# A change to a kernel

A Trainium2 kernel in raw Bass. Each change is traced through the code before it is run; then its result is given, and at the end why.

## The inputs

From the reference program:

~~~python
D_MODEL = 1024
BATCH = 1
SEQ = 512
DEPTH = 2
N_EVEN = (DEPTH + 1) // 2
N_ODD = DEPTH // 2
DN_ALPHA = (2 * DEPTH) ** 0.25
DN_BETA = (8 * DEPTH) ** -0.25
LN_EPS = 1e-5
RWKV_WIDTH = D_MODEL // 2
RWKV_HEAD_DIM = 64
RWKV_HEADS = RWKV_WIDTH // RWKV_HEAD_DIM
W_LORA = 64
A_LORA = 64
G_LORA = 128
RWKV_GN_EPS = 64e-5
RWKV_COLS = 3 * RWKV_WIDTH + W_LORA + A_LORA + G_LORA
RWKV_SPLITS = [RWKV_WIDTH, 2 * RWKV_WIDTH, 3 * RWKV_WIDTH, 3 * RWKV_WIDTH + W_LORA, 3 * RWKV_WIDTH + W_LORA + A_LORA]
LRU_WIDTH = D_MODEL // 2
LRU_BLOCKS = 8
LRU_BLOCK = LRU_WIDTH // LRU_BLOCKS
LRU_C = 8.0
LRU_CONV = 4
EVEN_IN = RWKV_COLS + 2 * LRU_WIDTH
EVEN_MIX = RWKV_WIDTH + LRU_WIDTH
CONF_WIDTH = D_MODEL // 2
CONF_CONV = 31
SSM_INNER = D_MODEL
SSM_HEAD_DIM = 64
SSM_HEADS = SSM_INNER // SSM_HEAD_DIM
SSM_GROUPS = 2
SSM_HEADS_PER_GROUP = SSM_HEADS // SSM_GROUPS
SSM_STATE = 128
SSM_CONV = 4
SSM_CHUNK = 128
SSM_XBC = SSM_INNER + 2 * SSM_GROUPS * SSM_STATE
N_MEM = 256
~~~

The reference program's inputs, by name, type and shape:

~~~text
x: float32 [1, 512, 1024]
mem: float32 [1, 256, 1024]
ev_w_in: float32 [1, 1024, 2816]
ev_mu: float32 [1, 1792]
ev_w0: float32 [1, 512]
ev_w2: float32 [1, 64, 512]
ev_a0: float32 [1, 512]
ev_a2: float32 [1, 64, 512]
ev_g2: float32 [1, 128, 512]
ev_k_k: float32 [1, 512]
ev_k_a: float32 [1, 512]
ev_r_k: float32 [1, 8, 64]
ev_gn_g: float32 [1, 512]
ev_gn_b: float32 [1, 512]
ev_lru_conv_w: float32 [1, 4, 512]
ev_lru_conv_b: float32 [1, 512]
ev_lru_wa: float32 [1, 8, 64, 64]
ev_lru_ba: float32 [1, 512]
ev_lru_wx: float32 [1, 8, 64, 64]
ev_lru_bx: float32 [1, 512]
ev_lru_lam: float32 [1, 512]
ev_w_out: float32 [1, 1024, 1024]
od_w_in: float32 [1, 1024, 3600]
od_cf_conv_w: float32 [1, 31, 512]
od_cf_conv_b: float32 [1, 512]
od_cf_ln_g: float32 [1, 512]
od_cf_ln_b: float32 [1, 512]
od_ssm_conv_w: float32 [1, 4, 1536]
od_ssm_conv_b: float32 [1, 1536]
od_dt_bias: float32 [1, 16]
od_a_log: float32 [1, 16]
od_d_skip: float32 [1, 16]
od_ssm_norm_g: float32 [1, 1024]
od_w_out: float32 [1, 1536, 1024]
xa_wq: float32 [2, 1024, 1024]
xa_wk: float32 [2, 1024, 1024]
xa_wv: float32 [2, 1024, 1024]
xa_wo: float32 [2, 1024, 1024]
ffn_w1: float32 [2, 1024, 4096]
ffn_w2: float32 [2, 4096, 1024]
ln_mix_g: float32 [2, 1024]
ln_mix_b: float32 [2, 1024]
ln_mem_g: float32 [2, 1024]
ln_mem_b: float32 [2, 1024]
ln_ffn_g: float32 [2, 1024]
ln_ffn_b: float32 [2, 1024]
~~~

## The kernel

This version passes the check below. Parts that the changes do not touch are left out, as marked.

~~~python
from collections import deque
from contextlib import ExitStack
import concourse.bass as bass
from concourse import mybir
F32 = mybir.dt.float32
F32R = mybir.dt.float32r
ALU = mybir.AluOpType
ACT = mybir.ActivationFunctionType
AX_X = mybir.AxisListType.X
P = 128
T = 512
D = 1024
KD = D // P
NT = T // P
# ... lines 15 to 72 left out
for _name, _count in STREAM:
    _down = _name.startswith("down")
    for _i in range(_count):
# ... lines 76 to 78 left out
        _slot = min(range(_slots), key=lambda n: -1 if _used[n] is None else _used[n])
# ... lines 80 to 95 left out
def made_ahead(c):
    n = c + 1
    while n < N_CHUNKS and (SLOT_PREV[n] is None or SLOT_PREV[n] < c):
# ... lines 99 to 192 left out
def build(nc, x_tok, x_feat, mem_feat, weights, vectors, lora, lru_w, ln_rows, out):
    with ExitStack() as ctx:
        base = (nc.sbuf_base + 31) // 32 * 32
        place = {"at": base}
        def sb(name, shape, dt=F32, at=None):
# ... lines 198 to 200 left out
            if at is None:
# ... lines 202 to 394 left out
        def of(stg, suffix, n):
            return S(FAMILY[stg] + suffix), BEFORE[stg] + n
        def made(kind, n):
            return S("mixer_mm"), MADE[kind][n - 1]
        def out_sem(stg, n):
            return of(stg, "_out", RELEASED.get((stg, n), n))
# ... lines 401 to 412 left out
        def _(sp):
# ... lines 414 to 424 left out
            for c in PLAIN[2:]:
                if RAW_PREV[c] is not None:
# ... lines 427 to 449 left out
                if c == FIRST["in1"] + 8:
                    sp.wait_ge(*of("lnt0_2", "_mm", KD))
# ... lines 452 to 626 left out
        def _(pe):
# ... lines 628 to 1155 left out
            def attention(l):
# ... lines 1157 to 1162 left out
                def scores(hp, first, last):
                    for t in range(first, last):
                        o = take(f"s{l}", 4 * hp + t)
                        tok = slice(t * P, t * P + P)
                        for q in range(2):
                            hd = 2 * hp + q
                            pe.wait_ge(*of(f"q{l}", "_out", 2 * hd + 2))
# ... lines 1170 to 1187 left out
                def values(hp, q, first=0, last=2):
# ... lines 1189 to 1191 left out
                    pe.wait_ge(*of(f"pt{l}_{hp}", "_hi", 4))
# ... lines 1193 to 1205 left out
                feature_major(f"q{l}", 8, act_hi, act_lo, T, ready_hi=lambda k: of(f"lnt{l}_0", "_hi", k + 1),
                              ready_lo=lambda k: of(f"lnt{l}_0", "_out", k + 1),
# ... lines 1208 to 1220 left out
                token_major(f"wo{l}", NT, KD, act_hi, act_lo, ready=lambda k: of(f"pv{l}_{k // 4}", "_out", k % 4 + 1),
                            by_token=True)
            def seven_products(l, q):
                stg, d = f"down{l}_{q}", QUARTERS * l + q
                for j, (_, _, pair, after) in enumerate(PRODUCTS):
                    first = BANK_PAIR[pair]
                    if after is None:
                        o = [take(stg, first + t) for t in range(2)]
                    else:
                        pe.wait_ge(*of(stg, "_out", 2 * after + 2))
# ... lines 1231 to 1233 left out
                    def product(k, t, a, w):
                        return pe.matmul(o[t][:], a[:, k, t * P:t * P + P],
                                         w(c0 + k // 2)[:, k % 2 * HALF:k % 2 * HALF + HALF],
                                         start=(after is None and k == 0 and a is x_high and w == hi_slot),
# ... lines 1238 to 1275 left out
            def mlp(l):
                for q in range(QUARTERS):
                    feature_major(f"up{l}_{q}", 8, act_hi, act_lo, T,
                                  ready_hi=(lambda k: of(f"lnt{l}_1", "_hi", k + 1)) if q == 0 else None,
                                  ready_lo=lambda k: of(f"lnt{l}_1", "_out", k + 1),
# ... lines 1281 to 1287 left out
            for l in range(2):
                if l == 0:
                    even_mixer()
                else:
                    feature_major("in1", 29, act_hi, act_lo, T, ready_hi=lambda k: of("lnt0_2", "_hi", k + 1),
                                  ready_lo=lambda k: of("lnt0_2", "_out", k + 1),
# ... lines 1294 to 1310 left out
        def _(act):
# ... lines 1312 to 1322 left out
            def split(upto):
                while n_split[0] < min(upto, N_CHUNKS):
# ... lines 1325 to 1334 left out
                    if SLOT_PREV[c] is not None:
# ... lines 1336 to 1346 left out
            def copy_hi(stg, i, dst, n=T):
                done(act.activation(dst, bank(stg, i)[:, 0:n], ACT.Copy), FAMILY[stg] + "_hi")
# ... lines 1349 to 1537 left out
            def feature_hi(l, which, k):
                stg = f"lnt{l}_{which}"
                c = 8 * (3 * l + which) + k
                act.wait_ge(*of(stg, "_mm", k + 1))
                done(act.activation(act_hi[:, k], bank(stg, k)[:], ACT.Identity, bias=V("lnb", c), scale=V("lng", c)),
                     "lnt_hi")
                if k % 2:
                    if k > 1:
                        act.wait_ge(*of(stg, "_out", k - 1))
# ... lines 1547 to 1555 left out
            def attention(l):
# ... lines 1557 to 1580 left out
                def probs_hi(hp, first, last):
                    for t in range(first, last):
                        act.wait_ge(*of(f"pt{l}_{hp}", "_mm", t + 1))
                        done(act.activation(act_hi[:, 4 + 4 * hp:8 + 4 * hp, t * P:t * P + P],
                                            bank(f"pt{l}_{hp}", t)[:].rearrange("p (a t) -> p a t", a=4), ACT.Copy), "pt_hi")
                def values_hi(hp, first, last):
                    for n in range(first, last):
                        act.wait_ge(*of(f"pv{l}_{hp}", "_mm", n + 1))
# ... lines 1589 to 1820 left out
        def _(dve):
# ... lines 1822 to 2057 left out
                for q in range(2):
                    i, at = output_at(m, q)
                    done(tt(oall[:, m].rearrange("p (j q v) -> p q j v", q=2, v=RD)[:, q], heads(bank("ro", i)[:, at]),
                            bc(var.rearrange("p (j q) -> p q j", q=2)[:, q], RD), MUL), "ro_out")
            lru_lo(0)
            for m in range(2):
                group_variance(m)
            lru_lo(1)
            for m in range(2):
                group_scale(m)
            group_variance(2)
            lru_lo(2)
            group_variance(3)
            for m in range(2, 4):
                group_scale(m)
            lru_lo(3)
            for jj in range(4):
                y_ = p0[:, jj, PAD:PW]
                dve.wait_ge(*made("rback", jj + 1))
                if jj == 0:
                    dve.wait_ge(S("r_bias"), 4)
                done(stt(y_, bank("rback", jj)[:], V("gng", jj), BON[jj // 2][:, jj % 2], MUL, ADD), "rback_out")
                if jj == 0:
                    dve.wait_ge(S("rg_out"), 4)
                done(tt(y_, y_, RG[jj], MUL), "r_mix")
                if jj:
                    dve.wait_ge(S("mix_hi"), 4 + jj)
                    done(tt(act_lo[:, 3 + jj], p0[:, jj - 1, PAD:PW], f(act_hi[:, 3 + jj]), SUB), "mix_lo")
            dve.wait_ge(S("mix_hi"), 8)
            done(tt(act_lo[:, 7], p0[:, 3, PAD:PW], f(act_hi[:, 7]), SUB), "mix_lo")
            split(FIRST["out0"] + 1 + W_SLOTS)
            done(dve.tensor_copy(small[:, 255:256], small[:, 254:255]), "mix_done")
            n_rows = [0]
            def scale_rows(n, t):
                l, which = divmod(n, 3)
                dve.wait_ge(*of(f"lnt{l}_{which}", "_mm", 8))
                dve.wait_ge(S("gb_in"), 16 * (n + 1))
                step(tt(h[:, t], h[:, t], gb[:, 0], MUL))
            def shift_rows(n, t):
                done(tt(h[:, t], h[:, t], gb[:, 1], ADD), "h_ready")
            def normalise(n, t):
                row, mean, scale = h[:, t], lnmv[:, t, 0:1], lnsd[:, t:t + 1]
                if n == 5:
                    parts = [slice(half * HALF, half * HALF + HALF) for half in range(2)]
                    dve.wait_ge(S("gain_in"), 4)
                    if t == 0:
                        dve.wait_ge(S("ln_std"), NT * n + 1)
                        step(dve.reciprocal(scale, scale))
                        done(stt(lnmv[:, t, 1:2], mean, -1.0, scale, MUL, MUL), "ln_shift")
                        return
                    if t < NT - 1:
                        for half, part in enumerate(parts):
                            step(stt(row[:, part], row[:, part], mean, bank("gain", half)[:], SUB, MUL))
                        dve.wait_ge(S("ln_std"), NT * n + t + 1)
                        done(dve.reciprocal(scale, scale), "ln_shift")
                        return
                    for half, part in enumerate(parts):
                        step(stt(row[:, part], row[:, part], mean, bank("gain", half)[:], SUB, MUL))
                        if half == 0:
                            dve.wait_ge(S("ln_std"), NT * n + t + 1)
                            step(dve.reciprocal(scale, scale))
                        done(stt(row[:, part], row[:, part], scale, bank("gain", 2 + half)[:], MUL, ADD), "out_rows")
                    return
                dve.wait_ge(S("ln_std"), NT * n + t + 1)
                step(dve.reciprocal(scale, scale))
                if t in LN_ORDER[n % 3][:2]:
                    done(stt(lnmv[:, t, 1:2], mean, -1.0, scale, MUL, MUL), "ln_shift")
                else:
                    for part in (slice(0, HALF), slice(HALF, D)):
                        done(dve.tensor_scalar(row[:, part], row[:, part], mean, scale, SUB, MUL), "ln_last")
            def residual(stg, half, first, final=None):
                cols = slice(half * HALF, half * HALF + HALF)
                for t in range(NT):
                    if t < NT - 1:
                        n_rows[0] += 1
                        dve.wait_ge(S("tokens_mm"), n_rows[0])
                    else:
                        dve.wait_ge(S("chunk_done"), FIRST[stg] + (half + 1) * dict(STREAM)[stg] // 2)
                    if first:
                        ins = stt(h[:, t, cols], h[:, t, cols], ALPHA, bank(stg, half * NT + t)[:], MUL, ADD)
                    else:
                        ins = tt(h[:, t, cols], h[:, t, cols], bank(stg, half * NT + t)[:], ADD)
                    done(ins, FAMILY[stg] + "_out")
                    if final is not None:
                        step(dve.bn_stats(lnst[:, t, 6 * half:6 * half + 6], h[:, t, cols]))
                        if half:
                            done(dve.bn_aggr(lnmv[:, t], lnst[:, t]), "ln_var")
                            if final == 5:
                                normalise(final, t)
                            elif t or final % 3:
                                normalise_after(final, t)
            def normalise_after(n, t):
                k = f"k{n // 3}"
                if n % 3:
                    for u in ((), (0, 1), (2,), (3,))[t]:
                        normalise(n, u)
                    return
                if t < 3:
                    normalise(n, t - 1)
                if t == 2:
                    split(FIRST[k] + W_SLOTS)
                if t == 3:
                    split(FIRST[k] + 1 + W_SLOTS)
                    normalise(n, 2)
                    split(FIRST[k] + 2 + W_SLOTS)
                    normalise(n, 3)
            ln_n = [0]
# ... lines 2165 to 2177 stand in the diff
                n8 = 8 * MEM
                done(tt(aux_lo[:].rearrange("p a t -> p (a t)")[:, 0:n8], stage[:].rearrange("p a t -> p (a t)")[:, 0:n8],
                        f(aux_hi[:].rearrange("p a t -> p (a t)")[:, 0:n8]), SUB), "mem_split")
            def attention(l):
                split(FIRST[f"k{l}"] + W_SLOTS)
                for i in range(8):
                    chunk(f"k{l}", i)
                    dve.wait_ge(*of(f"k{l}", "_hi", i + 1))
                    done(tt(k_lo[:, i], bank(f"k{l}", i)[:, 0:MEM], f(k_hi[:, i]), SUB), "k_out")
                for half in range(2):
                    for i in range(4):
                        for k in range(4 * half + i + (half + i > 0), min(4 * half + i + 2, KD)):
                            feature_lo(l, 0, k)
                        chunk(f"v{l}", 4 * half + i)
                    n_rows[0] += 1
                    for m in range(2):
                        cols = slice(half * HALF, half * HALF + HALF)
                        dve.wait_ge(*of(f"v{l}", "_hi", 2 * half + m + 1))
                        done(tt(v_lo[:, m, cols], bank(f"v{l}", 2 * half + m)[:], f(v_hi[:, m, cols]), SUB), "v_out")
                def row_max(n):
                    dve.wait_ge(*of(f"s{l}", "_mm", n + 1))
                    step(dve.tensor_reduce(small[:, 160 + 2 * n:162 + 2 * n],
                                           bank(f"s{l}", n)[:].rearrange("p (q m) -> p q m", q=2), AX_X, ALU.max))
                    done(dve.tensor_scalar(small[:, 128 + 2 * n:130 + 2 * n], small[:, 160 + 2 * n:162 + 2 * n],
                                           -1.0 / 16, None, MUL), "p_max")
                def inverse_sums(first, last):
                    for n in range(first, last):
                        dve.wait_ge(*of(f"s{l}", "_out", n + 1))
                        done(dve.reciprocal(small[:, 176 + 2 * n:178 + 2 * n], small[:, 144 + 2 * n:146 + 2 * n]),
                             "p_inverse")
                def probs_lo(hp, first, last):
                    for t in range(first, last):
                        dve.wait_ge(*of(f"pt{l}_{hp}", "_hi", t + 1))
                        dst = slice(t * P, t * P + P)
                        at = slice(4 + 4 * hp, 8 + 4 * hp)
                        done(tt(act_lo[:, at, dst], bank(f"pt{l}_{hp}", t)[:].rearrange("p (a t) -> p a t", a=4),
                                f(act_hi[:, at, dst]), SUB), "pt_out")
                def values_lo(hp, first, last):
                    for n in range(first, last):
                        dve.wait_ge(*of(f"pv{l}_{hp}", "_hi", n + 1))
                        i = 4 * hp + n
                        done(tt(act_lo[:, i], bank(f"pv{l}_{hp}", n)[:], f(act_hi[:, i]), SUB), "pv_out")
                for i in range(8):
                    chunk(f"q{l}", i)
                    dve.wait_ge(*of(f"q{l}", "_hi", i + 1))
                    done(tt(aux_lo[:, i], bank(f"q{l}", i)[:], f(aux_hi[:, i]), SUB), "q_out")
                    if i == 5:
                        row_max(0)
                        row_max(1)
                    if i == 6:
                        inverse_sums(0, 2)
                        row_max(2)
                        row_max(3)
                inverse_sums(2, 4)
                probs_lo(0, 0, 2)
                row_max(4)
                row_max(5)
                row_max(6)
                inverse_sums(4, 5)
                probs_lo(0, 2, 4)
                inverse_sums(5, 6)
                row_max(7)
                inverse_sums(6, 7)
                split(FIRST[f"wo{l}"] + W_SLOTS)
                inverse_sums(7, 8)
                last_probs = stage[:, 7].rearrange("p (q m) -> p q m", q=2)
                done(tt(last_probs, last_probs, bc(small[:, 190:192], MEM), MUL), "p_inverse")
                values_lo(0, 0, 2)
                probs_lo(1, 0, 2)
                probs_lo(1, 2, 4)
                values_lo(0, 2, 4)
                values_lo(1, 0, 4)
                for half in range(2):
                    for i in range(4 - half):
                        (chunk if i < 3 - half else ahead)(f"wo{l}", 4 * half + i)
                        if half == 0:
                            scale_rows(3 * l, i)
                            shift_rows(3 * l, i)
# ... lines 2256 to 2262 stand in the diff
                    terms = {"t3": (("b22", "b12"), SUB, None), "t2": (("b11",), ADD, "t3"), "t1": (("b12", "b11"), SUB, None),
                             "t4": (("b21",), SUB, "t2")}[name]
                    for block in terms[0]:
                        dve.wait_ge(*block_in(block, d))
                    first = b_block(terms[0][0], m)
                    second = T_OPERAND[terms[2]][:, m] if terms[2] else b_block(terms[0][1], m)
                    done(tt(T_OPERAND[name][:, m], first, second, terms[1]), "t_sum")
                def operand_lo(d, j):
                    n = 7 * d + j
                    dve.wait_ge(*operand_ready("hi", n + 1))
                    high, low = operand_at(n)
                    done(tt(low, A_OPERAND[PRODUCTS[j][0]], f(high), SUB), "x_split")
                def add_product(q, j):
                    stg, d = f"down{l}_{q}", QUARTERS * l + q
                    rows, half = ADDED_TO[j]
                    cols = slice(half * HALF, half * HALF + HALF)
                    for n in range(2):
                        t = 2 * (1 - rows) + n
                        if n == 0:
                            dve.wait_ge(S("down_mm"), 7 * d + j + 1)
                        else:
                            dve.wait_ge(S("chunk_done"), FIRST[stg] + 2 * j + 2)
                        o = bank(stg, BANK_PAIR[PRODUCTS[j][2]] + n)[:]
                        if q == 0 and ADDED_TO.index((rows, half)) == j:
                            ins = stt(h[:, t, cols], h[:, t, cols], ALPHA, o, MUL, ADD)
                        else:
                            ins = tt(h[:, t, cols], h[:, t, cols], o, ADD)
                        done(ins, "down_out")
                        if q == QUARTERS - 1 and j >= 3:
                            step(dve.bn_stats(lnst[:, t, 6 * half:6 * half + 6], h[:, t, cols]))
                            if j >= 5:
                                done(dve.bn_aggr(lnmv[:, t], lnst[:, t]), "ln_var")
                                for u in ((), (0, 1), (2,) if l else (), (3,) if l else (2, 3))[t]:
                                    normalise(3 * l + 2, u)
                def rows(t):
                    scale_rows(3 * l + 1, t)
                    shift_rows(3 * l + 1, t)
                for q in range(QUARTERS):
                    up, down, d = f"up{l}_{q}", f"down{l}_{q}", QUARTERS * l + q
                    for i in range(8):
                        if i == 0 and q:
                            add_product(q - 1, 6)
                        if q == 0 and i == 1:
                            rows(2)
                        split(made_ahead(FIRST[up] + i))
                        if 1 <= i < 4:
                            for m in range(2):
                                block_sum(d, T_ORDER[i - 1], m)
                        if i == 4:
                            dve.wait_ge(*of(up, "_out", 4))
                            done(tt(s3[:], a_block(0, 0), a_block(1, 0), SUB), "s_sum")
                            operand_lo(d, 0)
                        if i == 6:
                            for m in range(2):
                                block_sum(d, "t4", m)
                            operand_lo(d, 1)
                            if q == 0:
                                rows(1)
                        if q == 0 and i == 5:
                            rows(3)
                            rows(0)
                    for j in range(7):
                        if j:
                            add_product(q, j - 1)
                        last = q == QUARTERS - 1
                        if 1 <= j < 6 - last:
                            operand_lo(d, j + 1)
                        if last and j == 4:
                            operand_lo(d, 6)
                        if j == 0:
                            dve.wait_ge(*of(up, "_out", 8))
                            done(tt(a_block(1, 0), a_block(1, 0), a_block(1, 1), ADD), "s_sum")
                            done(tt(a_block(0, 0), a_block(1, 0), a_block(0, 0), SUB), "s_sum")
                        for m in range(2):
                            if not last or j < 5:
                                split(made_ahead(FIRST[down] + 2 * j + m))
                        if j == 3:
                            done(tt(a_block(0, 1), a_block(0, 1), a_block(0, 0), SUB), "s_sum")
                add_product(QUARTERS - 1, 6)
                if l == 0:
                    split(FIRST["in1"] + 1)
            dve.wait_ge(S("h_moved"), 16)
            for half in range(2):
                for i in range(4):
                    (chunk if i < 3 else ahead)("out0", 4 * half + i)
                    if half and i == 0:
                        memory(0)
                residual("out0", half, True, 0)
            attention(0)
# ... lines 2352 to 2358 stand in the diff
                    j, k = divmod(n, DVE_TAPS)
                    k += POOL_TAPS + 1
                    at = CP - (CONF_TAPS - 1) + k
                    acc = bank("cacc", j)[:]
                    dve.wait_ge(S("c_first"), j + 1)
                    step(stt(acc, cu[:, j, at:at + T], V("ccw", 4 * k + j), acc, MUL, ADD))
            def conf_sum(j):
                dve.wait_ge(S("pool_add"), (POOL_TAPS - 1) * (j + 1))
                done(tt(cacc[:, j], bank("cacc", j)[:], cacc2[:, j % 2], ADD), "cacc_out")
            def ssd_conv(m):
                x_, d_ = bank("xbc", m), sconv[:, m % 2]
                dve.wait_ge(S("s_first"), m + 1)
                for k in range(1, 4):
                    ins = stt(d_[:, k:T], x_[:, 0:T - k], V("scw", 12 * (3 - k) + m), d_[:, k:T], MUL, ADD)
                    if k < 3:
                        step(ins)
                    else:
                        done(ins, "xbc_out")
            def taps_by(i):
                at = [0, 0, 0, 6, 11, 16, 21, 26, 31, 36, 36, 37, 38, 39, 40, 41, 42, 43, 44, 45, 45, 45, 50, 55, 60]
                return at[i] if i < len(at) else 4 * DVE_TAPS
            def by_head(ap):
                return ap.rearrange("p (h v) -> p h v", v=64)
            def values(c):
                for q in range(2):
                    dve.wait_ge(*made("sxt", 2 * c + q + 1))
                    done(tt(by_head(xdt(c)[:, q * HALF:q * HALF + HALF]), by_head(bank("sxt", 2 * c + q)[:]),
                            bc(stm[:, 0, c, 8 * q:8 * q + 8], 64), MUL), "sxt_out")
            def next_state(c):
                for g in range(2):
                    dve.wait_ge(*out_sem("sst", 2 * c - 2 + g + 1))
                    cols = slice(g * HALF, g * HALF + HALF)
                    nxt = by_head(prev[:, c, cols])
                    step(tt(nxt, by_head(prev[:, c - 1, cols]), bc(stm[:, 3, c, 8 * g:8 * g + 8], 64), MUL))
                    dve.wait_ge(*made("sst", 2 * c + g + 1))
                    done(tt(nxt, nxt, by_head(bank("sst", 2 * c + g)[:]), ADD), "sst_out")
            def grown(c):
                dve.wait_ge(S("h_moved"), 32)
                for g in range(2):
                    dve.wait_ge(*made("yoff", 2 * c - 2 + g + 1))
                    done(tt(by_head(yoff[:, c - 1, g * HALF:g * HALF + HALF]), by_head(bank("yoff", 2 * c - 2 + g)[:]),
                            bc(done_of(GROWTH, c)[:, 8 * g:8 * g + 8], 64), MUL), "yoff_out")
            counts["sst_out"] = 2
            step(dve.memset(cu[:, :, 0:CP], 0.0))
            for i in range(29):
                if i < 10:
                    split(FIRST["in1"] + i + W_SLOTS)
                if 2 <= i < 10 and i % 2 == 0:
                    j = i // 2 - 1
                    dve.wait_ge(S("cgate_out"), j + 1)
                    dve.wait_ge(S("chunk_done"), FIRST["in1"] + i)
                    done(tt(cu[:, j, CP:CP + T], bank("cval", j)[:], p1[:, 4 + j, PAD:PW], MUL), "cval_out")
                if 10 <= i < 22:
                    ssd_conv(i - 10)
                if 20 <= i < 24:
                    values(i - 20)
                if i == 28:
                    grown(2)
                if 10 <= i < 22 or i >= 26:
                    split(FIRST["in1"] + i + W_SLOTS)
                if i:
                    conf_taps(taps_by(i - 1), taps_by(i))
                if i in (10, 14, 22, 25):
                    conf_sum((10, 14, 22, 25).index(i))
                if 22 <= i < 26:
                    split(FIRST["in1"] + i + W_SLOTS)
                if i == 10:
                    dve.wait_ge(S("s_sums"), 1)
                    dve.wait_ge(S("masks"), 2)
                    raw = p1[0:16, DT, PAD:PW]
                    step(stt(sdt[:, 0], raw, 0.0, sdt[:, 0], ALU.max, ADD))
                    step(dve.tensor_scalar(raw, sdt[:, 0], small[0:16, 200:201], -1.0, MUL, MUL))
                    done(dve.tensor_tensor_scan(sdt[:, 1], m_scan[0:16], raw, 0.0, MUL, ADD), "s_acum")
                if i == 15:
                    for m in range(2):
                        dve.wait_ge(*made("stok", m + 1))
                        done(dve.tensor_copy(stm[:, m].rearrange("p c h -> p (c h)"), bank("stok", m)[:, 0:64]),
                             "stok_out")
                if i == 16:
                    dve.wait_ge(S("masks"), 4)
# ... lines 2439 to 2592 left out
~~~

## The check

Each version is built for the chip and then run in the instruction-level simulator with its race detector on. The run must end, and the outputs must be finite and agree with the reference within bounds. A version can fail by a data race, a semaphore race, a deadlock, NaN or inf, wrong values, a read of memory that it has not written, or a refusal by the build. The simulator fills memory that was never written with NaN and refuses most reads of bytes that still belong to an earlier tile.

## Change 1, to the kernel above

~~~diff
--- before.py
+++ after.py
@@ -2165,13 +2165,14 @@
             def feature_lo(l, which, k):
                 stg = f"lnt{l}_{which}"
                 c = 8 * (3 * l + which) + k
-                dve.wait_ge(*of(stg, "_hi", k + 1))
                 tmp = stage[:, 6 + k % 2]
                 if k % 2:
                     dve.wait_ge(S("lnt_sum"), 4 * ln_n[0] + k // 2 + 1)
                     ln_n[0] += k == KD - 1
                 else:
+                    dve.wait_ge(*of(stg, "_mm", k + 1))
                     step(dve.tensor_scalar(tmp, bank(stg, k)[:], V("lng", c), V("lnb", c), MUL, ADD))
+                dve.wait_ge(*of(stg, "_hi", k + 1))
                 done(tt(act_lo[:, k], tmp, f(act_hi[:, k]), SUB), "lnt_out")
             def memory(l):
                 dve.wait_ge(S("mem_hi"), l + 1)
@@ -2256,7 +2257,7 @@
                     residual(f"wo{l}", half, True, 3 * l + 1)
                 for k in range(KD):
                     feature_lo(l, 1, k)
-                    if k == 1:
+                    if k == 5:
                         split(FIRST[f"up{l}_0"] + 2)
             def mlp(l):
                 def block_sum(d, name, m):
@@ -2352,7 +2353,7 @@
             mlp(0)
             for k in range(KD):
                 feature_lo(0, 2, k)
-                if k == 1:
+                if k == 5:
                     split(FIRST["in1"] + 2)
             def conf_taps(first, last):
                 for n in range(first, last):
~~~

### Trace

1. The hunks, in order.
   - Hunk 1, `feature_lo`: the wait on `_hi` k+1 moves from the top to just before the subtraction. For even k, a wait on `_mm` k+1 now stands before the `tensor_scalar` that reads `bank(stg, k)` and writes `stage[:, 6]`. Odd k now waits on `lnt_sum`, then `_hi`.
   - Hunk 2, after the `wo` residuals: `split(FIRST[f"up{l}_0"] + 2)` moves from after k = 1 to after k = 5.
   - Hunk 3, before `conf_taps`: `split(FIRST["in1"] + 2)` moves the same way.

2. Names and operands. `of(stg, "_mm", k + 1)` is already used in that form by `feature_hi`: `act.wait_ge(*of(stg, "_mm", k + 1))`. `scale_rows` uses the same family with count 8. The target is therefore the k+1-th finished bank of the stage, and with k = 0..7 it runs 1..8. The `tensor_scalar` itself is unchanged: one PSUM input, two `[P,1]` scalars, SBUF output. It is legal.

3. Is the data in `bank(stg, k)` written before the new early read? PE's `_mm` count covers it, for k = 0, 4 and 6 alike. There is no stale read of PSUM.

4. Is `stage[:, 6]` free at k = 0, now that `_hi` no longer precedes the write? For k = 2, 4, 6 the previous reader of slot 6 is DVE's own subtraction at k - 2; whether it is done depends on `step` and `done`, whose bodies are left out. At k = 0 after attention, slot 6 may have held probabilities. Their earlier users lie partly in lines left out, so nothing is established against this write.

5. Odd k, for example k = 1: DVE waits `lnt_sum` at 4 * ln_n + 1, then `_hi` 2, then reads `stage[:, 7]` and `act_hi[:, 1]`. DVE makes no bank access of its own here. At k = 7 the target is 4 * ln_n + 4 and `ln_n` rises once, as before. Both operands of the subtraction are still waited for, and `act_hi[:, k]` is covered on even k as well because the `_hi` wait precedes `tt`.

6. Who else touches `bank(stg, k)` for even k? On ScalarE: `act.wait_ge(*of(stg, "_mm", k + 1))`, then `act.activation(act_hi[:, k], bank(stg, k)[:], ACT.Identity, ...)`, then the increment of `lnt_hi`. On VectorE, after the change: `dve.wait_ge(*of(stg, "_mm", k + 1))`, then `dve.tensor_scalar(tmp, bank(stg, k)[:], ...)`. Before the change, VectorE began only once `_hi` k+1 had counted that activation complete. Now both wait for the same PE increment.

7. Does anything else separate those two reads? Take k = 0: ScalarE needs `_mm` 1 and VectorE needs `_mm` 1, and neither printed path waits on the other before its read. Take k = 4: VectorE has passed `_hi` 4 through k = 3, which orders it after ScalarE's activation for k = 3, not the one for k = 4. ScalarE at k = 3 waits `_out` 2, which says nothing about VectorE's k = 4 read. At k = 6, VectorE's earlier `_hi` 6 again covers k = 5 only. So the pair is unordered for k = 0, 2, 4, 6 in every call, `lnt{l}_0`, `lnt{l}_1` and `lnt0_2`.

8. Are two reads harmless? The Trainium skill's PSUM page says not: ScalarE and VectorE accessing one bank and 32-partition quadrant at once raise `PSUM_COLLISION`, reads against reads included, and colliding readers mostly get wrong data. Both operands are `bank(stg, k)[:]`, so bank and quadrants coincide. The old first line of `feature_lo` was what kept them apart. The suspicion stands.

9. The moved splits. `feature_lo` k = 2..5 now runs before DVE's moved split. Could ScalarE or SP need that split before `_hi` 6? SP's loads test `RAW_PREV`, and ScalarE's split has a `SLOT_PREV` branch; the bodies and ScalarE's calls around `feature_hi` are left out. The printed lines show no cycle: `feature_hi` waits on `_mm` and on `_out` k - 1, and for k = 5 that is `_out` 4, which k = 3 of `feature_lo` supplies. The amount split is unchanged.

10. Weighing. Values, counts and operands hold on the printed lines, and no deadlock is shown. The one fault that follows from printed code is the unordered pair of reads of one PSUM bank by ScalarE and VectorE, released by the same `_mm` increment. It is met at the first even k, and the ordering is absent on every schedule. The remaining doubt is whether the detector counts two reads as a bank conflict. The forecast is a PSUM bank conflict, reported as a data race.

Verdict before the run: it fails with a data race (chance of passing: 25 in 100).

### Result

The version failed with a data race.

~~~text
PsumBankConflict: PSUM bank conflict (core 0): Activation READ(bank4) and the earlier DVE READ(bank4) both use PSUM bank 4, partitions 0-31, and nothing orders them: the earlier instruction is DVE instruction #272 and engine Activation is only synchronized with DVE instructions through #267.
Prior Instruction I-14712 : DVE TensorScalarPtr wait:S[lnt_mm]>=1 out=[dt.float32@stage_62_set+3072:[[4096, 128], [1, 512]]] in=[dt.float32@bank4_set:[[512, 128], [1, 512]], dt.float32@vec_66_set+286:[[384, 128], [1, 1]], dt.float32@vec_66_set+334:[[384, 128], [1, 1]]] op0=AluOpType.mult reverse0=False op1=AluOpType.add reverse1=False apply_transpose=False is_tensor_scalar_addr=False is_scalar_tensor_tensor=False is_tensor_tensor_scan=False negate_second_output=False  update:S[dve_step]++1
Current Instruction I-11427 : ACT Activation wait:S[lnt_mm]>=1 out=[dt.float32r@act_hi_54_set:[[6144, 128], [1, 512]]] in=[dt.float32@bank4_set:[[512, 128], [1, 512]], dt.float32@vec_66_set+334:[[384, 128], [1, 1]], dt.float32@vec_66_set+286:[[384, 128], [1, 1]], 0] func=ActivationFunctionType.Identity  update:S[lnt_hi]++1
~~~

## Why change 1 failed

Another version passed the same check. Against the failing version:

~~~diff
--- before.py
+++ after.py
@@ -2138,6 +2138,8 @@
                     else:
                         ins = tt(h[:, t, cols], h[:, t, cols], bank(stg, half * NT + t)[:], ADD)
                     done(ins, FAMILY[stg] + "_out")
+                    if half and t == NT - 1 and final is not None and final % 3 == 1:
+                        normalise(final, 2)
                     if final is not None:
                         step(dve.bn_stats(lnst[:, t, 6 * half:6 * half + 6], h[:, t, cols]))
                         if half:
@@ -2149,7 +2151,7 @@
             def normalise_after(n, t):
                 k = f"k{n // 3}"
                 if n % 3:
-                    for u in ((), (0, 1), (2,), (3,))[t]:
+                    for u in ((), (0, 1), (), (3,))[t]:
                         normalise(n, u)
                     return
                 if t < 3:
@@ -2165,14 +2167,13 @@
             def feature_lo(l, which, k):
                 stg = f"lnt{l}_{which}"
                 c = 8 * (3 * l + which) + k
+                dve.wait_ge(*of(stg, "_hi", k + 1))
                 tmp = stage[:, 6 + k % 2]
                 if k % 2:
                     dve.wait_ge(S("lnt_sum"), 4 * ln_n[0] + k // 2 + 1)
                     ln_n[0] += k == KD - 1
                 else:
-                    dve.wait_ge(*of(stg, "_mm", k + 1))
                     step(dve.tensor_scalar(tmp, bank(stg, k)[:], V("lng", c), V("lnb", c), MUL, ADD))
-                dve.wait_ge(*of(stg, "_hi", k + 1))
                 done(tt(act_lo[:, k], tmp, f(act_hi[:, k]), SUB), "lnt_out")
             def memory(l):
                 dve.wait_ge(S("mem_hi"), l + 1)
~~~

In the failing `feature_lo`, even k waits `dve.wait_ge(*of(stg, "_mm", k + 1))` and then runs the `tensor_scalar` on `bank(stg, k)[:]`. `feature_hi` waits on the same `_mm` count before its Identity activation of `bank(stg, k)[:]`. The wait on `_hi` k+1 now comes only before the subtraction, after the bank has been read.

The message shows the first case, k = 0. I-14712 on DVE and I-11427 on Activation both carry `wait:S[lnt_mm]>=1`, both read bank 4 in full, and the output offset 3072 is 6 * 512, which is `stage[:, 6]`. One PE increment releases both. Activation is synchronized with DVE only through #267, while the read is #272.

The rule is in the Trainium skill's PSUM page and in the message: two engines may not be in one bank and quadrant at once, reads against reads included.

In the passing kernel `_hi` k+1 stood first, so DVE began only after the activation had completed. The repair puts that wait back at the top and drops the `_mm` wait, which restores the order and so cures the fault. Its other lines only move `normalise(final, 2)` on DVE for `final % 3 == 1` and put no order between these two reads. On a chip harm is possible whenever the two reads overlap: the page reports `PSUM_COLLISION` and mostly wrong data for colliding readers.

The trace in hindsight. Steps 6 to 8 decided it: the same `_mm` target on both engines, no wait between the reads, and the rule that reads collide too. The message shows the k = 0 case with its shared `lnt_mm` wait.

Step 7's "in every call" goes further than the printed lines: in `lnt{l}_0`, for example, DVE reaches k = 6 after waiting on `v{l}` `_hi` 2, and ScalarE's order around that copy is left out. The run shows only k = 0 of the first call.

The doubt in step 10, whether the detector counts two reads as a bank conflict, is settled: it does. Step 9 rested partly on left-out lines. The passing version leaves the later splits in place, so they cause no failure there. Step 4 left the earlier write to `stage[:, 6]` at k = 0 open, and the result does not settle it: the run stopped on the bank, and the repair puts `_hi` ahead of that write again.

To carry over. When a wait on another engine's completion is replaced by a wait on the producer, check whether the old wait also kept two readers of one PSUM bank apart; ScalarE and VectorE reads of the same bank and quadrant need an order.
